# A change to a kernel

A Trainium2 kernel in Tile. Each change is traced through the code before it is run; then its result is given, and at the end why.

## The reference

~~~python
import math
import jax, jax.numpy as jnp
from jax import lax
import numpy as np
D_MODEL = 1024
BATCH = 1
SEQ = 512
DEPTH = 2
CHUNK = 64
POOL_WIDTH = D_MODEL // 2
POOL_WINDOWS = (2, 4, 8, 16)
N_POOL_GROUPS = len(POOL_WINDOWS)
POOL_GROUP = POOL_WIDTH // N_POOL_GROUPS
ATTN_WIDTH = D_MODEL - POOL_WIDTH
HEAD_DIM = 64
N_HEADS = ATTN_WIDTH // HEAD_DIM
ROPE_DIM = HEAD_DIM // 4
ROPE_THETA = 500000.0
IDX_HEADS = 8
IDX_DIM = 64
IDX_ROPE_DIM = IDX_DIM // 4
TOPK_MAX = 256
Q_BLOCK = 64
D_FF = 4 * D_MODEL
EPS = 1e-6
SPLITS = (POOL_WIDTH, ATTN_WIDTH, ATTN_WIDTH, ATTN_WIDTH, IDX_HEADS * IDX_DIM, IDX_DIM, IDX_HEADS)
IN_WIDTH = sum(SPLITS)
SPLIT_POINTS = tuple(int(v) for v in np.cumsum(SPLITS)[:-1])
kernel_name = "hymba_pool_dsa_sandwich_trunk"
def rms_norm(x, g):
    xf = x.astype(jnp.float32)
    y = xf * lax.rsqrt(jnp.mean(xf * xf, axis=-1, keepdims=True) + EPS)
    return (y * g.astype(jnp.float32)).astype(x.dtype)
def rope_partial(x, pos, rot_dim):
    half = rot_dim // 2
    inv = ROPE_THETA ** (-jnp.arange(half, dtype=jnp.float32) / half)
    ang = pos.astype(jnp.float32)[..., None] * inv
    cos = jnp.cos(ang)[:, :, None, :]
    sin = jnp.sin(ang)[:, :, None, :]
    x1 = x[..., :half].astype(jnp.float32)
    x2 = x[..., half:rot_dim].astype(jnp.float32)
    rot = jnp.concatenate([x1 * cos - x2 * sin, x2 * cos + x1 * sin], axis=-1)
    return jnp.concatenate([rot.astype(x.dtype), x[..., rot_dim:]], axis=-1)
def pool_mixer(u, w_pool, pool_scale):
    B, S, _ = u.shape
    ug = u.reshape(B, S, N_POOL_GROUPS, POOL_GROUP)
    cs = jnp.cumsum(ug.astype(jnp.float32), axis=1)
    t = jnp.arange(S)
    outs = []
    for g, w in enumerate(POOL_WINDOWS):
        c = cs[:, :, g]
        lagged = jnp.pad(c, ((0, 0), (w, 0), (0, 0)))[:, :S]
        cnt = jnp.minimum(t + 1, w).astype(jnp.float32)[None, :, None]
        outs.append((c - lagged) / cnt - ug[:, :, g].astype(jnp.float32))
    d = jnp.stack(outs, axis=2).astype(u.dtype)
    y = jnp.einsum('bsgc,gcd->bsgd', d, w_pool)
    return y.reshape(B, S, POOL_WIDTH) * pool_scale
def dsa_attention(q, k, v, iq, ik, iw, topk):
    B, S = q.shape[0], q.shape[1]
    n_blocks = S // Q_BLOCK
    key_chunk = jnp.arange(S) // CHUNK
    ik32 = ik.astype(jnp.float32)
    def block(i):
        start = i * Q_BLOCK
        qb = lax.dynamic_slice_in_dim(q, start, Q_BLOCK, axis=1)
        iqb = lax.dynamic_slice_in_dim(iq, start, Q_BLOCK, axis=1).astype(jnp.float32)
        iwb = lax.dynamic_slice_in_dim(iw, start, Q_BLOCK, axis=1).astype(jnp.float32)
        q_chunk = (start + jnp.arange(Q_BLOCK)) // CHUNK
        allowed = key_chunk[None, :] <= q_chunk[:, None]
        logits = jnp.einsum('bqhd,bsd->bqhs', iqb, ik32) * (IDX_DIM ** -0.5)
        score = jnp.einsum('bqh,bqhs->bqs', iwb, jax.nn.relu(logits))
        score = jnp.where(allowed[None], score, -jnp.inf)
        top_val, top_idx = lax.top_k(score, topk)
        valid = jnp.isfinite(top_val)
        kg = jax.vmap(lambda kk, idx: kk[idx])(k, top_idx)
        vg = jax.vmap(lambda vv, idx: vv[idx])(v, top_idx)
        s = jnp.einsum('bqhd,bqkhd->bqhk', qb.astype(jnp.float32), kg.astype(jnp.float32)) * (HEAD_DIM ** -0.5)
        s = jnp.where(valid[:, :, None, :], s, -jnp.inf)
        p = jax.nn.softmax(s, axis=-1)
        o = jnp.einsum('bqhk,bqkhd->bqhd', p, vg.astype(jnp.float32))
        return o.astype(q.dtype)
    out = lax.map(block, jnp.arange(n_blocks))
    return jnp.transpose(out, (1, 0, 2, 3, 4)).reshape(B, S, N_HEADS * HEAD_DIM)
def setup_inputs(seed: int = 0) -> dict:
    key = jax.random.key(seed)
    ks = jax.random.split(key, 12)
    f32 = jnp.float32
    def gain(k):
        return 1.0 + 0.02 * jax.random.normal(k, (DEPTH, D_MODEL), f32)
    x = jax.random.normal(ks[0], (BATCH, SEQ, D_MODEL), f32)
    positions = jnp.broadcast_to(jnp.arange(SEQ, dtype=jnp.int32)[None, :], (BATCH, SEQ)).astype(jnp.int32)
    return {
        "x": x,
        "positions": positions,
        "g_pre_mix": gain(ks[1]),
        "w_in": jax.random.normal(ks[2], (DEPTH, D_MODEL, IN_WIDTH), f32) * D_MODEL ** -0.5,
        "w_pool": jax.random.normal(ks[3], (DEPTH, N_POOL_GROUPS, POOL_GROUP, POOL_GROUP), f32) * POOL_GROUP ** -0.5,
        "pool_scale": 1.0 + 0.02 * jax.random.normal(ks[4], (DEPTH, POOL_WIDTH), f32),
        "w_out": jax.random.normal(ks[5], (DEPTH, D_MODEL, D_MODEL), f32) * D_MODEL ** -0.5,
        "g_post_mix": gain(ks[6]),
        "g_pre_ffn": gain(ks[7]),
        "w_ff1": jax.random.normal(ks[8], (DEPTH, D_MODEL, D_FF), f32) * D_MODEL ** -0.5,
        "w_ff2": jax.random.normal(ks[9], (DEPTH, D_FF, D_MODEL), f32) * D_FF ** -0.5,
        "g_post_ffn": gain(ks[10]),
    }
def reference(x, positions, g_pre_mix, w_in, w_pool, pool_scale, w_out, g_post_mix,
              g_pre_ffn, w_ff1, w_ff2, g_post_ffn):
    B, S, _ = x.shape
    topk = min(TOPK_MAX, S // 4)
    for l in range(DEPTH):
        h = rms_norm(x, g_pre_mix[l])
        proj = h @ w_in[l]
        u_pool, q, k, v, iq, ik, iw = jnp.split(proj, SPLIT_POINTS, axis=-1)
        q = rope_partial(q.reshape(B, S, N_HEADS, HEAD_DIM), positions, ROPE_DIM)
        k = rope_partial(k.reshape(B, S, N_HEADS, HEAD_DIM), positions, ROPE_DIM)
        v = v.reshape(B, S, N_HEADS, HEAD_DIM)
        iq = rope_partial(iq.reshape(B, S, IDX_HEADS, IDX_DIM), positions, IDX_ROPE_DIM)
        ik = rope_partial(ik[:, :, None, :], positions, IDX_ROPE_DIM)[:, :, 0, :]
        iw = iw * (IDX_HEADS ** -0.5)
        a_out = pool_mixer(u_pool, w_pool[l], pool_scale[l])
        b_out = dsa_attention(q, k, v, iq, ik, iw, topk)
        mix = jnp.concatenate([a_out, b_out], axis=-1) @ w_out[l]
        x = x + rms_norm(mix, g_post_mix[l])
        h = rms_norm(x, g_pre_ffn[l])
        f = jnp.square(jax.nn.relu(h @ w_ff1[l])) @ w_ff2[l]
        x = x + rms_norm(f, g_post_ffn[l])
    return x
_drawn_inputs = setup_inputs
def setup_inputs(seed=0):
    import zlib
    import numpy as np
    out = dict(_drawn_inputs(seed))
    spreads = {}
    factors = {'pool_scale': 9.402,
     'g_pre_ffn': 2.922,
     'g_post_ffn': 9.391,
     'g_pre_mix': 2.849,
     'g_post_mix': 3.01}
    for name, (base, spread) in spreads.items():
        noise = np.random.default_rng([zlib.crc32(name.encode()), seed]).standard_normal(out[name].shape)
        drawn = base * np.exp(spread * noise) if base else spread * noise
        out[name] = __import__('jax').numpy.asarray(drawn.astype(out[name].dtype))
    for name, factor in factors.items():
        out[name] = (out[name] * factor).astype(out[name].dtype)
    return out
~~~

## The kernel

This version passes the check below. Parts that the changes do not touch are left out, as marked.

~~~python
import math
from contextlib import ExitStack
import numpy as np
import concourse.bass as bass
import concourse.tile as tile
from concourse import mybir
from concourse.masks import make_identity
from concourse._compat import with_exitstack
F32 = mybir.dt.float32
F32R = mybir.dt.float32r
I32 = mybir.dt.int32
AF = mybir.ActivationFunctionType
OP = mybir.AluOpType
P = 128
S = 512
NT = S // P
D = 1024
KC = D // P
# ... lines 19 to 26 left out
WINDOWS = (2, 4, 8, 16)
IDX_W = 584
WMAX = 584
# ... lines 30 to 35 stand in the diff
def mod_2pi_pieces(value, bits, count):
    out, rest = [], value
    for _ in range(count):
        if rest == 0.0:
            out.append(0.0)
            continue
        e = math.floor(math.log2(abs(rest))) - bits + 1
        piece = round(rest / 2.0 ** e) * 2.0 ** e
        out.append(piece)
        rest -= piece
    return out
def two_pi_exact():
    from fractions import Fraction
    return 2 * Fraction(314159265358979323846264338327950288419716939937510, 10 ** 50)
def centred_pieces(power, bits, count):
    from fractions import Fraction
    tp = two_pi_exact()
    if power is None:
        rest = tp
    else:
        v = Fraction(2 ** power)
        rest = v - round(v / tp) * tp
    out = []
    for _ in range(count):
        f = abs(float(rest))
        e = math.floor(math.log2(f)) - bits + 1
        unit = Fraction(2) ** e
        piece = round(rest / unit) * unit
# ... lines 64 to 72 stand in the diff
        self.n_load = self.n_split = 0
        self.raw = {}
        self.split_engine = lambda i: "pool"
    def add(self, src, r0, nrows, c0, ncols):
        ids = []
        for r in range(r0, r0 + nrows, 2 * P):
            k = len(self.loads)
            n = min(2, (r0 + nrows - r) // P)
            self.loads.append((src, r, n, c0, ncols))
            for j in range(n):
                ids.append(len(self.chunks))
                self.chunks.append((k, j, ncols))
        return ids
    def start(self):
        for _ in range(NRAW):
            self._load()
        for _ in range(NWS):
            self._split()
    def _load(self):
        if self.n_load >= len(self.loads):
            return
        src, r, n, c0, ncols = self.loads[self.n_load]
# ... lines 95 to 108 stand in the diff
        raw = self.raw[k][:, j, :n]
# ... lines 110 to 117 stand in the diff
    def get(self, i):
        assert i < self.n_split, (i, self.n_split)
        return self.tiles[i]
    def done(self):
        self._split()
@with_exitstack
# ... lines 124 to 144 stand in the diff
        return t4p.tile([P, 1024], F32R, name=name, tag="t4")
# ... lines 146 to 161 stand in the diff
        p["idx"] = ws.add(w_in[l], 0, D, OFF_I, IDX_W)
        p["k"] = ws.add(w_in[l], 0, D, OFF_K, 512)
# ... lines 164 to 175 stand in the diff
                p["ff1", b] = ws.add(w_ff1[l], 0, D, 512 * b, 512)
            for hf in range(2):
                p["ff2", g, hf] = ws.add(w_ff2[l], 1024 * g, 1024, 512 * hf, 512)
        plan.append(p)
    gains = {}
# ... lines 181 to 187 stand in the diff
    identf = cst.tile([P, P], F32, name="identf")
    make_identity(nc, identf)
    ident = cst.tile([P, P], F32R, name="ident")
    dve.tensor_copy(ident, identf)
    neg_half = cst.tile([P, 1], F32, name="neg_half")
    pool.memset(neg_half, -0.5)
    recip = cst.tile([P, 16], F32, name="recip")
# ... lines 195 to 208 stand in the diff
        invt = cst.tile([P, 1, 8], F32, name="invt")
        for j in range(8):
            pool.memset(invt[:, 0, j:j + 1], float(inv[j]))
        shp = [P, NT, 8]
        buf = t4p.tile([P, 8, NT, 8], F32, name="ropebuf", tag="t4")
        ang, m1, m2, nn, tv, a2, a3, a4 = [buf[:, i] for i in range(8)]
        dve.tensor_tensor(ang, posf.to_broadcast(shp), invt.to_broadcast(shp), op=OP.mult)
        def nearest(dst, src, e):
            magic = 1.5 * 2.0 ** (23 + e)
            dve.tensor_scalar(dst, src, magic, None, op0=OP.add)
            dve.tensor_scalar(dst, dst, magic, None, op0=OP.subtract)
        def madd(acc, src, c):
            dve.scalar_tensor_tensor(acc, src, c, acc, op0=OP.mult, op1=OP.add)
        nearest(m1, ang, 21)
        dve.tensor_tensor(tv, ang, m1, op=OP.subtract)
        nearest(m2, tv, 11)
        dve.tensor_tensor(tv, tv, m2, op=OP.subtract)
        dve.tensor_scalar(m1, m1, 2.0 ** -21, None, op0=OP.mult)
        dve.tensor_scalar(m2, m2, 2.0 ** -11, None, op0=OP.mult)
# ... lines 228 to 243 left out
        for hf in range(2):
# ... lines 245 to 257 left out
    def pre_norm(t, gain):
# ... lines 259 to 262 left out
        rs = rstd_of([ss])
        for hf in range(2):
            c = slice(512 * hf, 512 * hf + 512)
            dve.scalar_tensor_tensor(h[:, c], xs[t][:, c], rs, gain[:, c], op0=OP.mult, op1=OP.mult)
            ps = pm("hT")
# ... lines 268 to 270 left out
            hi = A[:, 0, 4 * hf:4 * hf + 4, t * P:(t + 1) * P]
# ... lines 272 to 274 left out
    def post_norm(t, halves, gain):
        big = t8("pn").bitcast(F32)
        ss = small(2, "ss2")
        for hf in range(2):
            act.activation(big[:, 512 * hf:512 * hf + 512], halves[hf], AF.Square,
                           accum_out=ss[:, hf:hf + 1])
        rs = rstd_of([ss[:, 0:1], ss[:, 1:2]])
        for hf in range(2):
# ... lines 283 to 286 left out
    def mm3(ps, lhs, rhs, first, last):
        for i, (a, b) in enumerate(PASSES):
            pe.matmul(ps, lhs(a), rhs(b), start=first and i == 0, stop=last and i == 2)
    def tok(t):
        return slice(t * P, (t + 1) * P)
# ... lines 292 to 299 left out
    def heads_stacked(dst_hl, row, heads):
        r = row.rearrange("p (h o d) -> p h o d", o=1, d=HD)
        act.activation(dst_hl[:, :, 0:1], r, AF.Copy)
        dve.tensor_tensor(dst_hl[:, :, 1:2], r, dst_hl[:, :, 0:1].bitcast(F32), op=OP.subtract)
    def heads_doubled(dst, row, heads):
        r = row.rearrange("p (h o d) -> p h o d", o=1, d=HD).to_broadcast([P, heads, 2, HD])
        act.activation(dst[:, 0], r, AF.Copy)
        dve.tensor_tensor(dst[:, 1], r, dst[:, 0].bitcast(F32), op=OP.subtract)
    def transposed(dst, srcs, eng):
        ps = pm("tr", F32R)
        n = len(srcs)
        for j, s_ in enumerate(srcs):
            pe.transpose(ps[:, j * P:(j + 1) * P], s_, ident)
        pv = ps[:, :n * P].rearrange("p (a b) -> p a b", a=n)
        if eng == "act":
            act.activation(dst, pv, AF.Copy)
        else:
            dve.tensor_copy(dst, pv)
    def fl(ap):
        return ap.rearrange("p a b -> p (a b)")
    for t in range(NT):
        pre_norm(t, gains["pre_mix", 0])
    for l in range(DEPTH):
# ... lines 323 to 332 stand in the diff
        work, iqS = {}, {}
        score = {}
        for t in range(NT):
            n = P * (t + 1)
            banks = [psg.tile([P, 512], F32, name="pi", tag="pg")[:, :292] for _ in range(2)]
            for kc in range(KC):
                w = ws.get(p["idx"][kc])
                for hf in range(2):
                    mm3(banks[hf], lambda a: A[:, a, kc, tok(t)],
                        lambda b: w[:, b, 292 * hf:292 * hf + 292], kc == 0, kc == KC - 1)
                if t == NT - 1:
                    ws.done()
            row = t2("irow")
            act.activation(row[:, 0:292], banks[0], AF.Copy)
            act.activation(row[:, 292:576], banks[1][:, 0:284], AF.Copy)
            iw = small(8, "iw")
            act.activation(iw, banks[1][:, 284:292], AF.Copy, scale=float(np.float32(8 ** -0.5)))
            rope(row[:, :576], t, 9)
            hl = t4("ihl")
            hs = hl[:, :].rearrange("p (h a d) -> p h a d", h=8, a=2)
            heads_stacked(hs, row[:, 0:512], 8)
            ikh = t4("ikh")[:, 0:256].rearrange("p (a h o d) -> p a h o d", a=2, h=1, o=2)
            heads_doubled(ikh, row[:, 512:576], 1)
            iq = t4("iqS").rearrange("p (h n) -> p h n", h=8)
            for g in range(2):
                transposed(iq[:, 4 * g:4 * g + 4], [hl[:, (4 * g + j) * P:(4 * g + j + 1) * P] for j in range(4)],
                           "act" if g else "dve")
            transposed(ikD[:, :, tok(t)], [ikh[:, a].rearrange("p h o d -> p (h o d)") for a in range(2)], "act")
# ... lines 361 to 367 stand in the diff
                act.activation(r, ps, AF.Relu, scale=0.125)
                if h == 0:
                    dve.tensor_scalar(acc, r, iw[:, 0:1], 0.0, op0=OP.mult, op1=OP.add)
                else:
                    dve.scalar_tensor_tensor(acc, r, iw[:, h:h + 1], acc, op0=OP.mult, op1=OP.add)
            pool.memset(acc[0:64, n - 64:n], NOT_ALLOWED)
        bias = {}
        def select(t):
            n = P * (t + 1)
            acc = score[t]
            b = wkp.tile([P, n], F32, name=f"bias{t}", tag=f"bias{t}")
            bias[t] = b
            if n > TOPK:
                m8 = small(8, "m8")
                for i in range(TOPK // 8):
                    src = acc if i == 0 else b
                    dve.max(m8, src)
                    dve.match_replace(b, m8, src, REPLACED)
                dve.tensor_scalar(b, b, 2.0 * NOT_ALLOWED, None, op0=OP.is_le)
            else:
                dve.tensor_scalar(b, acc, 0.9 * NOT_ALLOWED, None, op0=OP.is_gt)
            dve.scalar_tensor_tensor(b, acc, 0.0, b, op0=OP.mult, op1=OP.is_lt)
            dve.tensor_scalar(b, b, 1.0, MASKED, op0=OP.subtract, op1=OP.mult)
        def rows_block(ids, evac):
            banks = [pg() for _ in range(NT)]
            for kc in range(KC):
                w = ws.get(ids[kc])
                for t in range(NT):
                    mm3(banks[t], lambda a: A[:, a, kc, tok(t)], lambda b: w[:, b, :512],
                        kc == 0, kc == KC - 1)
                ws.done()
            for t in range(NT):
                evac(t, banks[t])
        def evac_k(t, ps):
            row = t2("krow")[:, :512]
            act.activation(row, ps, AF.Copy)
            rope(row, t, H)
            hl = t4("khl")
            heads_stacked(hl.rearrange("p (h a d) -> p h a d", h=8, a=2), row, 8)
            for g in range(2):
                transposed(kS[:, 4 * g:4 * g + 4, tok(t)],
                           [hl[:, (4 * g + j) * P:(4 * g + j + 1) * P] for j in range(4)],
                           "act" if g else "dve")
        def evac_q(t, ps):
# ... lines 412 to 419 stand in the diff
        def evac_v(t, ps):
# ... lines 421 to 474 stand in the diff
                    st = small(4, "st")
                    dve.tensor_tensor_reduce(s, ps, bias[t], 1.0, -3.0e38, OP.add, OP.max, st[:, 0:1])
                    dve.tensor_scalar(st[:, 1:2], st[:, 0:1], -0.125, None, op0=OP.mult)
                    act.activation(s, s, AF.Exp, scale=0.125, bias=st[:, 1:2], accum_out=st[:, 2:3])
                    dve.reciprocal(st[:, 3:4], st[:, 2:3])
                    dve.tensor_scalar(s, s, st[:, 3:4], None, op0=OP.mult)
                    pt = pm("pt")
                    for c in range(nk):
                        pe.transpose(pt[:, c * P:(c + 1) * P], s[:, c * P:(c + 1) * P], identf)
# ... lines 484 to 523 stand in the diff
        facc = None
        for g in range(4):
# ... lines 526 to 553 stand in the diff
                        w = ws.get(ids[kc])
                        for j in range(4):
                            mm3(banks[j], lambda a: w[:, a, j * P:(j + 1) * P], lambda b: A[:, b, kc, :],
                                kc == 0, kc == KC - 1)
                        ws.done()
                    for j in range(4):
                        evac_f(j, banks[j], slice(0, S))
            if facc is None:
                facc = c0p.tile([P, NT, D], F32, name="facc", tag="c0")
            for hf in range(2):
                ids = p["ff2", g, hf]
                cs = slice(512 * hf, 512 * hf + 512)
                banks = [pg() for _ in range(NT)]
                last = g == 3 and hf == 1
# ... lines 568 to 574 stand in the diff
                    ws.done()
                if last:
                    for t in range(NT):
                        for c in range(4, KC):
                            step(c, t)
                            if t == NT - 1:
                                ws.done()
                for t in range(NT):
                    if g == 0:
                        act.activation(facc[:, t, cs], banks[t], AF.Copy)
                    else:
                        dve.tensor_tensor(facc[:, t, cs], banks[t], facc[:, t, cs], op=OP.add)
        for t in range(NT):
            post_norm(t, [facc[:, t, 0:512], facc[:, t, 512:1024]], gains["post_ffn", l])
# ... lines 589 to 595 stand in the diff
    import concourse.bacc as bacc
    from concourse.bass_utils import run_bass_kernel_spmd
    nc = bacc.Bacc("TRN2", target_bir_lowering=False, num_devices=1, dynamic_dma_scratch_size=1024)
    arrays, args = {}, []
    for name in _INS:
        a = np.ascontiguousarray(inputs[name])
        arrays[f"in_{name}_dram"] = a
        args.append(nc.dram_tensor(f"in_{name}_dram", a.shape, mybir.dt.from_np(a.dtype),
                                   kind="ExternalInput").ap())
    args.append(nc.dram_tensor("out_0_dram", (1, S, D), F32, kind="ExternalOutput").ap())
    with tile.TileContext(nc) as tc:
        hymba_trunk(tc, *args)
    r = run_bass_kernel_spmd(nc, [arrays], core_ids=[0])
    return r.results[0]["out_0_dram"]
~~~

## The check

Each version is built for the chip and then run in the instruction-level simulator with its race detector on. The run must end, and the outputs must be finite and agree with the reference within bounds. A version can fail by a data race, a semaphore race, a deadlock, NaN or inf, wrong values, a read of memory that it has not written, or a refusal by the build. The simulator fills memory that was never written with NaN and refuses most reads of bytes that still belong to an earlier tile. Tile gives a tile its slot at its first write; tiles of one tag take their slots in the order in which the code first writes them, while other ready work may be reordered; a deadlock over slots is found when the kernel is built.

## Change 1, to the kernel above

~~~diff
--- before.py
+++ after.py
@@ -30,6 +30,7 @@
 OFF_POOL, OFF_Q, OFF_K, OFF_V, OFF_I = 0, 512, 1024, 1536, 2048
 NWS = 8
 NRAW = 2
+OUT_ORDER = (0, 1, 2, 3, 4, 5, 6, 7)
 REPLACED = -3.0e38
 NOT_ALLOWED = -1.0e38
 MASKED = 1.0e30
@@ -64,9 +65,192 @@
         out.append(float(piece))
         rest -= piece
     return out
+class Planner:
+    LATENCY = {("pe", "pe"): 0, ("pe", "act"): 197, ("pe", "dve"): 197,
+               ("act", "act"): 34, ("act", "dve"): 152, ("act", "pe"): 377, ("act", "pool"): 170,
+               ("dve", "dve"): 127, ("dve", "act"): 128, ("dve", "pe"): 362, ("dve", "pool"): 203,
+               ("pool", "pool"): 102, ("pool", "dve"): 74, ("pool", "act"): 100, ("pool", "pe"): 309}
+    DMA_LANDS = 1600
+    CELL = 64
+    def __init__(self, nc):
+        self.nc = nc
+        self.ops = []
+        self.writer, self.readers = {}, {}
+        self.rings, self.before, self.first = {}, {}, {}
+        self.touched = {}
+    def engine(self, name, real):
+        return _Recorder(self, name, real)
+    def new_tile(self, ring, bufs, ap):
+        tiles = self.rings.setdefault(ring, [])
+        name = ap.tensor.name
+        self.before[name] = (tiles[-bufs] if len(tiles) >= bufs else None, tiles[-1] if tiles else None)
+        self.touched[name] = []
+        tiles.append(name)
+    def cells(self, ap):
+        name = ap.tensor.name
+        if name not in self.touched:
+            return None, ()
+        dims = list(ap.ap)
+        step = dims[0][0]
+        start, off = divmod(ap.offset, step) if step else (0, ap.offset)
+        rows = dims[0][1]
+        halves = (0, 1) if rows > 64 else ((1,) if start >= 64 else (0,))
+        offs = [off]
+        for st, n in dims[1:-1]:
+            offs = [o + st * i for o in offs for i in (range(n) if st else (0,))]
+        st, n = dims[-1] if len(dims) > 1 else (1, 1)
+        width = 1 + abs(st) * (n - 1)
+        out = set()
+        for o in offs:
+            for c in range(o // self.CELL, (o + width - 1) // self.CELL + 1):
+                for h in halves:
+                    out.add((name, c, h))
+        return name, out
+    def record(self, engine, cost, fn, writes, reads):
+        i = len(self.ops)
+        deps, soft = set(), set()
+        names = set()
+        for ap in list(writes) + list(reads):
+            name, _ = self.cells(ap)
+            if name is None or name in names:
+                continue
+            names.add(name)
+            if not self.touched[name]:
+                old, prev = self.before[name]
+                if old is not None:
+                    deps.update(self.touched[old])
+                    self.touched[old] = None
+                if prev is not None and self.touched[prev]:
+                    soft.add(self.touched[prev][0])
+            else:
+                soft.add(self.touched[name][0])
+            self.touched[name].append(i)
+        for ap in reads:
+            for c in self.cells(ap)[1]:
+                if c in self.writer:
+                    deps.add(self.writer[c])
+                self.readers.setdefault(c, []).append(i)
+        for ap in writes:
+            for c in self.cells(ap)[1]:
+                if c in self.writer:
+                    deps.add(self.writer[c])
+                deps.update(self.readers.get(c, ()))
+                self.writer[c] = i
+                self.readers[c] = []
+        deps.discard(i)
+        self.ops.append((engine, cost, fn, deps, soft - deps))
+    def lag(self, a, b):
+        ea, eb = self.ops[a][0], self.ops[b][0]
+        if ea == "sp":
+            return self.DMA_LANDS
+        return self.LATENCY.get((ea, eb), 150)
+    def issue(self):
+        for o in self.ops: o[2]()
+        self.planned=0
+        return
+        import heapq
+        ops = self.ops
+        n = len(ops)
+        succ = [[] for _ in range(n)]
+        missing = [0] * n
+        for i, (_, _, _, deps, soft) in enumerate(ops):
+            for d in deps:
+                succ[d].append((i, True))
+            for d in soft:
+                succ[d].append((i, False))
+            missing[i] = len(deps) + len(soft)
+        rank = [0.0] * n
+        for i in range(n - 1, -1, -1):
+            tail = 0.0
+            for j, hard in succ[i]:
+                tail = max(tail, rank[j] + (self.lag(i, j) if hard else -ops[i][1]))
+            rank[i] = ops[i][1] + tail
+        ready = [0.0] * n
+        free, waiting, able = {}, {}, {}
+        for e in {o[0] for o in ops}:
+            free[e], waiting[e], able[e] = 0.0, [], []
+        for i in range(n):
+            if not missing[i]:
+                heapq.heappush(waiting[ops[i][0]], (0.0, i))
+        left = n
+        while left:
+            best = None
+            for e in free:
+                if able[e]:
+                    t = free[e]
+                elif waiting[e]:
+                    t = max(free[e], waiting[e][0][0])
+                else:
+                    continue
+                if best is None or t < best[0]:
+                    best = (t, e)
+            t, e = best
+            while waiting[e] and waiting[e][0][0] <= t:
+                _, i = heapq.heappop(waiting[e])
+                heapq.heappush(able[e], (self.key(i, rank), i))
+            _, i = heapq.heappop(able[e])
+            end = t + ops[i][1]
+            free[e] = end
+            ops[i][2]()
+            left -= 1
+            for j, hard in succ[i]:
+                ready[j] = max(ready[j], end + self.lag(i, j) if hard else t)
+                missing[j] -= 1
+                if not missing[j]:
+                    heapq.heappush(waiting[ops[j][0]], (ready[j], j))
+        self.planned = max(free.values())
+    def key(self, i, rank):
+        return -rank[i]
+class _Ring:
+    def __init__(self, planner, pool, bufs):
+        self.planner, self.pool, self.bufs = planner, pool, bufs
+    def tile(self, shape, dtype, name, tag=None):
+        ap = self.pool.tile(shape, dtype, name=name, tag=tag or name)
+        self.planner.new_tile((id(self.pool), tag or name), self.bufs, ap)
+        return ap
+class _Recorder:
+    def __init__(self, planner, name, real):
+        self.planner, self.name, self.real = planner, name, real
+    def __getattr__(self, method):
+        def call(*args, **kw):
+            out = kw["out"] if "out" in kw else args[0]
+            writes = [out] + ([kw["accum_out"]] if kw.get("accum_out") is not None else [])
+            if method == "tensor_tensor_reduce":
+                writes.append(args[7])
+            reads = [a for k, a in list(enumerate(args))[1:] + list(kw.items())
+                     if isinstance(a, bass.AP) and k not in ("out", "accum_out") and all(a is not w for w in writes)]
+            self.planner.record(self.name, self.cost(method, args, kw, out, reads),
+                                lambda: getattr(self.real, method)(*args, **kw), writes, reads)
+        return call
+    def cost(self, method, args, kw, out, reads):
+        def free(ap):
+            return math.prod(c for _, c in list(ap.ap)[1:])
+        def psum(ap):
+            return ap.space == bass.MemoryType.PSUM
+        n = free(out)
+        scalars = sum(free(a) == 1 and n > 1 for a in reads)
+        if self.name == "pe":
+            if method == "transpose":
+                return 56 if args[1].dtype == F32R else 109
+            return max(n / 2.4 + 2.5, 107 if free(args[1]) > 64 else 56)
+        if self.name == "act":
+            accum = kw.get("accum_out") is not None
+            return (53 if any(psum(a) for a in reads[:1]) else 93) + n / 1.2 + 93 * (accum + scalars)
+        if self.name == "dve":
+            if method in ("max", "match_replace"):
+                return 70 + 1.04 * free(args[-1] if method == "max" else args[2])
+            fast = method in ("tensor_copy", "tensor_scalar") and not any(psum(a) for a in [out] + reads)
+            return 70 + (0.52 if fast else 1.04) * n + 60 * scalars
+        if self.name == "pool":
+            if method == "memset":
+                return 50
+            return (70 + 1.2 * n) if method == "tensor_scalar" else (464 if n == 1 else 50 + 2.3 * n)
+        nbytes = math.prod(c for _, c in out.ap) * 4
+        return max(450.0, nbytes / 360.0)
 class WeightStream:
-    def __init__(self, nc, raw_pool, ws_pool):
-        self.nc, self.raw_pool, self.ws_pool = nc, raw_pool, ws_pool
+    def __init__(self, engines, raw_pool, ws_pool):
+        self.act, self.dve, self.pool, self.sp = engines
+        self.raw_pool, self.ws_pool = raw_pool, ws_pool
         self.loads = []
         self.chunks = []
         self.tiles = []
@@ -95,14 +279,13 @@
         t = self.raw_pool.tile([P, 2, WMAX], F32, name="wraw")
         self.raw[self.n_load] = t
         self.n_load += 1
-        self.nc.sync.dma_start(
+        self.sp.dma_start(
             t[:, :n, :ncols],
             src[r:r + n * P, c0:c0 + ncols].rearrange("(c p) n -> p c n", p=P))
     def _split(self):
         i = self.n_split
         if i >= len(self.chunks):
             return
-        nc = self.nc
         k, j, n = self.chunks[i]
         while k >= self.n_load:
             self._load()
@@ -110,8 +293,8 @@
         w = self.ws_pool.tile([P, 2, WMAX], F32R, name="ws")
         self.tiles.append(w)
         self.n_split += 1
-        nc.scalar.activation(w[:, 0, :n], raw, AF.Copy)
-        eng = nc.vector if self.split_engine(i) == "dve" else nc.gpsimd
+        self.act.activation(w[:, 0, :n], raw, AF.Copy)
+        eng = self.dve if self.split_engine(i) == "dve" else self.pool
         eng.tensor_tensor(w[:, 1, :n], raw, w[:, 0, :n].bitcast(F32), op=OP.subtract)
         if j == self.loads[k][2] - 1:
             self._load()
@@ -124,21 +307,31 @@
 def hymba_trunk(ctx: ExitStack, tc: tile.TileContext, x, positions, g_pre_mix, w_in, w_pool,
                 pool_scale, w_out, g_post_mix, g_pre_ffn, w_ff1, w_ff2, g_post_ffn, out):
     nc = tc.nc
-    pe, act, dve, pool = nc.tensor, nc.scalar, nc.vector, nc.gpsimd
-    cst = ctx.enter_context(tc.tile_pool(name="cst", bufs=1))
-    c0p = ctx.enter_context(tc.tile_pool(name="c0p", bufs=1))
-    c1p = ctx.enter_context(tc.tile_pool(name="c1p", bufs=1))
-    c2p = ctx.enter_context(tc.tile_pool(name="c2p", bufs=1))
-    gp = ctx.enter_context(tc.tile_pool(name="gp", bufs=2))
-    rawp = ctx.enter_context(tc.tile_pool(name="rawp", bufs=NRAW))
-    wsp = ctx.enter_context(tc.tile_pool(name="wsp", bufs=NWS))
-    t8p = ctx.enter_context(tc.tile_pool(name="t8p", bufs=2))
-    t4p = ctx.enter_context(tc.tile_pool(name="t4p", bufs=4))
-    t2p = ctx.enter_context(tc.tile_pool(name="t2p", bufs=6))
-    wkp = ctx.enter_context(tc.tile_pool(name="wkp", bufs=1))
-    tiny = ctx.enter_context(tc.tile_pool(name="tiny", bufs=8))
-    psg = ctx.enter_context(tc.tile_pool(name="psg", bufs=4, space=bass.MemoryType.PSUM))
-    psm = ctx.enter_context(tc.tile_pool(name="psm", bufs=4, space=bass.MemoryType.PSUM))
+    planner = Planner(nc)
+    pe, act, dve, pool, sp = [planner.engine(n, e) for n, e in (
+        ("pe", nc.tensor), ("act", nc.scalar), ("dve", nc.vector), ("pool", nc.gpsimd), ("sp", nc.sync))]
+    ctx.enter_context(tc.manual_schedule())
+    ctx.enter_context(nc.allow_non_contiguous_dma("rows of four bytes: positions and scales"))
+    def ring(name, bufs, space=bass.MemoryType.SB):
+        return _Ring(planner, ctx.enter_context(tc.tile_pool(name=name, bufs=bufs, space=space)), bufs)
+    cst = ring("cst", 1)
+    c0p = ring("c0p", 1)
+    c1p = ring("c1p", 1)
+    c2a = ring("c2a", 1)
+    c2b = ring("c2b", 1)
+    gp = ring("gp", 2)
+    rawp = ring("rawp", NRAW)
+    wsp = ring("wsp", NWS)
+    t8p = ring("t8p", 2)
+    t4p = ring("t4p", 4)
+    mxp = ring("mxp", 1)
+    t2p = ring("t2p", 6)
+    wkp = ring("wkp", 1)
+    tiny = ring("tiny", 4)
+    psg = ring("psg", 4, space=bass.MemoryType.PSUM)
+    psm = ring("psm", 2, space=bass.MemoryType.PSUM)
+    pss = ring("pss", 1, space=bass.MemoryType.PSUM)
+    pso = ring("pso", 1, space=bass.MemoryType.PSUM)
     def t8(name):
         return t8p.tile([P, 2048], F32R, name=name, tag="t8")
     def t4(name):
@@ -146,16 +339,18 @@
     def t2(name):
         return t2p.tile([P, WMAX], F32, name=name, tag="t2")
     def small(n, name):
-        return tiny.tile([P, 8], F32, name=name, tag="tiny")[:, :n]
+        return tiny.tile([P, 8], F32, name=name, tag=name)[:, :n]
     def pg(name="pg"):
         return psg.tile([P, 512], F32, name=name, tag="pg")
     def pm(name="pm", dt=F32):
         return psm.tile([P, 512], dt, name=name, tag="pm")
+    def pq(i, name="pq"):
+        return (pso if i % 2 else pss).tile([P, 512], F32, name=name, tag="po" if i % 2 else "pq")
     xs = [cst.tile([P, D], F32, name=f"x{t}") for t in range(NT)]
     for t in range(NT):
-        nc.sync.dma_start(xs[t], x[0, t * P:(t + 1) * P, :])
+        sp.dma_start(xs[t], x[0, t * P:(t + 1) * P, :])
     A = cst.tile([P, 2, KC, S], F32R, name="A")
-    ws = WeightStream(nc, rawp, wsp)
+    ws = WeightStream((act, dve, pool, sp), rawp, wsp)
     plan = []
     for l in range(DEPTH):
         p = {}
@@ -164,12 +359,12 @@
         p["q"] = ws.add(w_in[l], 0, D, OFF_Q, 512)
         p["v"] = ws.add(w_in[l], 0, D, OFF_V, 512)
         p["pool"] = ws.add(w_in[l], 0, D, OFF_POOL, 512)
-        for pair in range(2):
+        for pair in (1, 0):
             ids = []
-            for r in range(0, D, 2 * P):
-                a = ws.add(w_out[l], r, 2 * P, 0, 512)
-                b = ws.add(w_out[l], r, 2 * P, 512, 512)
-                ids += [(a[0], b[0]), (a[1], b[1])]
+            for kc in OUT_ORDER[::2]:
+                a = ws.add(w_out[l], kc * P, 2 * P, 0, 512)
+                b = ws.add(w_out[l], kc * P, 2 * P, 512, 512)
+                ids += [(kc, a[0], b[0]), (kc + 1, a[1], b[1])]
             p["out", pair] = ids
         for g in range(4):
             for b in (2 * g, 2 * g + 1):
@@ -181,7 +376,7 @@
     def load_gain(key, src, l):
         gt = gp.tile([P, D], F32, name="gain", tag="gain")
         row = src[l:l + 1, :]
-        nc.sync.dma_start(gt, row.to_broadcast([P, D]))
+        sp.dma_start(gt, row.to_broadcast([P, D]))
         gains[key] = gt
     load_gain(("pre_mix", 0), g_pre_mix, 0)
     ws.start()
@@ -195,14 +390,12 @@
     for t in range(16):
         pool.memset(recip[:, t:t + 1], 1.0 / (t + 1))
     pscale = cst.tile([P, DEPTH, 4], F32, name="pscale")
-    with nc.allow_non_contiguous_dma("per-channel scales"):
-        nc.sync.dma_start(pscale, pool_scale.rearrange("l (g p) -> p l g", p=P))
+    sp.dma_start(pscale, pool_scale.rearrange("l (g p) -> p l g", p=P))
     cosT = cst.tile([P, NT, 16], F32, name="cosT")
     sinT = cst.tile([P, NT, 16], F32, name="sinT")
     def rope_tables():
         posi = cst.tile([P, NT], I32, name="posi")
-        with nc.allow_non_contiguous_dma("positions"):
-            nc.sync.dma_start(posi, positions.rearrange("o (t p) -> p (o t)", p=P))
+        sp.dma_start(posi, positions.rearrange("o (t p) -> p (o t)", p=P))
         posf = cst.tile([P, NT, 1], F32, name="posf")
         dve.tensor_copy(posf.rearrange("p t o -> p (t o)"), posi)
         inv = (np.float64(ROPE_THETA) ** (-np.arange(8) / 8.0)).astype(np.float32)
@@ -323,10 +516,10 @@
         p = plan[l]
         kS = c0p.tile([P, H, S], F32R, name="kS", tag="c0")
         ikD = c1p.tile([P, 2, S], F32R, name="ikD", tag="c1")
-        qrow = c2p.tile([P, NT, 512], F32, name="qrow", tag="c2")
+        qrow = c2a.tile([P, NT, 512], F32, name="qrow", tag="c2a")
         wp = cst.tile([P, 2, 4, P], F32R, name=f"wp{l}", tag="wp")
         wpr = t2("wpr")[:, :512]
-        nc.sync.dma_start(wpr.rearrange("p (g n) -> p g n", g=4), w_pool[l].rearrange("g p n -> p g n"))
+        sp.dma_start(wpr.rearrange("p (g n) -> p g n", g=4), w_pool[l].rearrange("g p n -> p g n"))
         act.activation(wp[:, 0], wpr.rearrange("p (g n) -> p g n", g=4), AF.Copy)
         pool.tensor_tensor(wp[:, 1], wpr.rearrange("p (g n) -> p g n", g=4), wp[:, 0].bitcast(F32),
                            op=OP.subtract)
@@ -361,7 +554,7 @@
             acc = wkp.tile([P, n], F32, name=f"sc{t}", tag=f"sc{t}")
             score[t] = acc
             for h in range(H):
-                ps = pm("lg")[:, :n]
+                ps = pq(h, "lg")[:, :n]
                 for a in range(2):
                     pe.matmul(ps, iq[:, h], ikD[:, a, :n], start=a == 0, stop=a == 1)
                 r = t2("relu")[:, :n]
@@ -412,8 +605,7 @@
             act.activation(qrow[:, t], ps, AF.Copy)
             rope(qrow[:, t], t, H)
         rows_block(p["k"], evac_k)
-        select(0)
-        select(1)
+        select(3)
         rows_block(p["q"], evac_q)
         select(2)
         vS = c1p.tile([P, 2, NT, 512], F32R, name="vS", tag="c1")
@@ -421,54 +613,29 @@
             act.activation(vS[:, 0, t], ps, AF.Copy)
             dve.tensor_tensor(vS[:, 1, t], ps, vS[:, 0, t].bitcast(F32), op=OP.subtract)
         rows_block(p["v"], evac_v)
-        select(3)
-        banks = [pg() for _ in range(4)]
-        for kc in range(KC):
-            w = ws.get(p["pool"][kc])
-            for g in range(4):
-                mm3(banks[g], lambda a: w[:, a, g * P:(g + 1) * P], lambda b: A[:, b, kc, :],
-                    kc == 0, kc == KC - 1)
-            ws.done()
-        for g in range(4):
-            win = WINDOWS[g]
-            u = t2("u")
-            pool.memset(u[:, 0:16], 0.0)
-            act.activation(u[:, 16:528], banks[g], AF.Copy)
-            cur, lag = u, 1
-            while lag < win:
-                lo = 16 - (win - 2 * lag)
-                nxt = t2("win")
-                pool.tensor_tensor(nxt[:, lo:528], cur[:, lo:528], cur[:, lo - lag:528 - lag], op=OP.add)
-                cur, lag = nxt, 2 * lag
-            d = t2("d")
-            dve.scalar_tensor_tensor(d[:, 0:512], cur[:, 16:528], 1.0 / win, u[:, 16:528],
-                                     op0=OP.mult, op1=OP.subtract)
-            e = small(8, "edge") if win <= 8 else t2("edge")
-            dve.tensor_tensor(e[:, :win - 1], cur[:, 16:16 + win - 1], recip[:, :win - 1], op=OP.mult)
-            dve.tensor_tensor(d[:, 0:win - 1], e[:, :win - 1], u[:, 16:16 + win - 1], op=OP.subtract)
-            dh = t4("dh").rearrange("p (a n) -> p a n", a=2)
-            act.activation(dh[:, 0], d[:, 0:512], AF.Copy)
-            pool.tensor_tensor(dh[:, 1], d[:, 0:512], dh[:, 0].bitcast(F32), op=OP.subtract)
-            ps = pm("mix")
-            mm3(ps, lambda a: wp[:, a, g, :], lambda b: dh[:, b, :], True, True)
-            sc = pscale[:, l, g:g + 1]
-            act.activation(A[:, 0, g, :], ps, AF.Copy, scale=sc)
-            dve.scalar_tensor_tensor(A[:, 1, g, :], ps, sc, A[:, 0, g, :].bitcast(F32),
-                                     op0=OP.mult, op1=OP.subtract)
+        select(1)
+        select(0)
+        early = c2b.tile([P, 2, 4, 2 * P], F32R, name="early", tag="c2b")
+        def mixed(a, c, t, rows=slice(0, P)):
+            if c >= 4 and t >= 2:
+                return early[rows, a, c - 4, tok(t - 2)]
+            return A[rows, a, c, tok(t)]
         def attention(t):
             nk = t + 1
             n = P * nk
-            qd = t8("qd").rearrange("p (a h n) -> p a h n", a=2, h=8)
-            heads_doubled(qd.rearrange("p a h (o d) -> p a h o d", o=2), qrow[:, t], 8)
-            qT = [t4("qT").rearrange("p (a h n) -> p a h n", a=2, h=4) for _ in range(2)]
+            qT = []
             for g in range(2):
+                qd = t4("qd").rearrange("p (a h n) -> p a h n", a=2, h=4)
+                heads_doubled(qd.rearrange("p a h (o d) -> p a h o d", o=2),
+                              qrow[:, t, 256 * g:256 * g + 256], 4)
+                qT.append(t4("qT").rearrange("p (a h n) -> p a h n", a=2, h=4))
                 for a in range(2):
-                    transposed(qT[g][:, a], [qd[:, a, 4 * g + j] for j in range(4)], "act" if a else "dve")
+                    transposed(qT[g][:, a], [qd[:, a, j] for j in range(4)], "act" if a else "dve")
             for hp in range(4):
                 pT = t8("pT").rearrange("p (a c b n) -> p a c b n", a=2, c=4, b=2)
                 for b in range(2):
                     h = 2 * hp + b
-                    ps = pm("s")[:, :n]
+                    ps = pq(0, "s")[:, :n]
                     for a in range(2):
                         pe.matmul(ps, qT[h // 4][:, a, h % 4], kS[:, h, :n], start=a == 0, stop=a == 1)
                     s = t2("s")[:, :n]
@@ -484,40 +651,79 @@
                     pv = pt[:, :n].rearrange("p (c n) -> p c n", c=nk)
                     act.activation(pT[:, 0, :nk, b], pv, AF.Copy)
                     dve.tensor_tensor(pT[:, 1, :nk, b], pv, pT[:, 0, :nk, b].bitcast(F32), op=OP.subtract)
-                po = pm("po")[:, :256]
+                po = pq(1, "po")[:, :256]
                 for c in range(nk):
                     mm3(po, lambda a: vS[:, a, c, hp * P:(hp + 1) * P], lambda b: fl(pT[:, b, c]),
                         c == 0, c == nk - 1)
                 for b in range(2):
                     rs = slice(64 * b, 64 * b + 64)
                     src = po[rs, b * P:(b + 1) * P]
-                    hi = A[rs, 0, 4 + hp, tok(t)]
+                    hi = mixed(0, 4 + hp, t, rs)
                     act.activation(hi, src, AF.Copy)
-                    dve.tensor_tensor(A[rs, 1, 4 + hp, tok(t)], src, hi.bitcast(F32), op=OP.subtract)
+                    dve.tensor_tensor(mixed(1, 4 + hp, t, rs), src, hi.bitcast(F32), op=OP.subtract)
+        mix_engine = dve
+        def pooling_mixer():
+            for g in range(4):
+                win = WINDOWS[g]
+                bank = pg("pool")
+                for kc in range(KC):
+                    w = ws.get(p["pool"][kc])
+                    mm3(bank, lambda a: w[:, a, g * P:(g + 1) * P], lambda b: A[:, b, kc, :],
+                        kc == 0, kc == KC - 1)
+                    if g == 3:
+                        ws.done()
+                mx = mxp.tile([P, 3, 544], F32, name="mx", tag="mx")
+                u, spare = mx[:, 0], [mx[:, 1], mx[:, 2]]
+                pool.memset(u[:, 0:16], 0.0)
+                act.activation(u[:, 16:528], bank, AF.Copy)
+                cur, lag = u, 1
+                while lag < win:
+                    lo = 16 - (win - 2 * lag)
+                    nxt = spare.pop(0)
+                    if cur is not u:
+                        spare.append(cur)
+                    mix_engine.tensor_tensor(nxt[:, lo:528], cur[:, lo:528], cur[:, lo - lag:528 - lag], op=OP.add)
+                    cur, lag = nxt, 2 * lag
+                d = spare[0]
+                dve.scalar_tensor_tensor(d[:, 0:512], cur[:, 16:528], 1.0 / win, u[:, 16:528],
+                                         op0=OP.mult, op1=OP.subtract)
+                e = u[:, 528:544]
+                dve.tensor_tensor(e[:, :win - 1], cur[:, 16:16 + win - 1], recip[:, :win - 1], op=OP.mult)
+                dve.tensor_tensor(d[:, 0:win - 1], e[:, :win - 1], u[:, 16:16 + win - 1], op=OP.subtract)
+                dh = mxp.tile([P, 2, 512], F32R, name="dh", tag="dh")
+                act.activation(dh[:, 0], d[:, 0:512], AF.Copy)
+                pool.tensor_tensor(dh[:, 1], d[:, 0:512], dh[:, 0].bitcast(F32), op=OP.subtract)
+                ps = pg("mix")
+                mm3(ps, lambda a: wp[:, a, g, :], lambda b: dh[:, b], True, True)
+                sc = pscale[:, l, g:g + 1]
+                act.activation(A[:, 0, g, :], ps, AF.Copy, scale=sc)
+                dve.scalar_tensor_tensor(A[:, 1, g, :], ps, sc, A[:, 0, g, :].bitcast(F32),
+                                         op0=OP.mult, op1=OP.subtract)
         load_gain(("post_mix", l), g_post_mix, l)
         load_gain(("pre_ffn", l), g_pre_ffn, l)
         def out_pair(pair):
             ids = p["out", pair]
             tt = (2 * pair, 2 * pair + 1)
             banks = [[pg() for _ in range(2)] for _ in tt]
-            for kc in range(KC):
+            for n, (kc, *halves) in enumerate(ids):
                 for i, t in enumerate(tt):
                     for hf in range(2):
-                        w = ws.get(ids[kc][hf])
-                        mm3(banks[i][hf], lambda a: A[:, a, kc, tok(t)], lambda b: w[:, b, :512],
-                            kc == 0, kc == KC - 1)
-                if kc % 2 == 1:
+                        w = ws.get(halves[hf])
+                        mm3(banks[i][hf], lambda a: mixed(a, kc, t), lambda b: w[:, b, :512],
+                            n == 0, n == KC - 1)
+                if n % 2 == 1:
                     for _ in range(4):
                         ws.done()
             for i, t in enumerate(tt):
                 post_norm(t, banks[i], gains["post_mix", l])
                 pre_norm(t, gains["pre_ffn", l])
+        attention(3)
+        pooling_mixer()
+        attention(2)
+        attention(1)
         attention(0)
-        attention(1)
+        out_pair(1)
         out_pair(0)
-        attention(2)
-        attention(3)
-        out_pair(1)
         load_gain(("post_ffn", l), g_post_ffn, l)
         if l + 1 < DEPTH:
             load_gain(("pre_mix", l + 1), g_pre_mix, l + 1)
@@ -526,28 +732,31 @@
             f1 = []
             for bi in range(2):
                 blk = 2 * g + bi
-                f = (c1p if bi == 0 else c2p).tile([P, 2, 4, S], F32R, name="f1", tag="c1" if bi == 0 else "c2")
+                if bi == 0:
+                    f = [c2a.tile([P, 4, S], F32R, name="f1h", tag="c2a"), c2b.tile([P, 4, S], F32R, name="f1l", tag="c2b")]
+                else:
+                    f = c1p.tile([P, 2, 4, S], F32R, name="f1", tag="c1")
+                    f = [f[:, 0], f[:, 1]]
                 f1.append(f)
                 ids = p["ff1", blk]
                 def evac_f(j, ps, cols):
                     r = t2("fr")[:, :ps.shape[1]]
                     act.activation(r, ps, AF.Relu)
                     dve.tensor_tensor(r, r, r, op=OP.mult)
-                    act.activation(f[:, 0, j, cols], r, AF.Copy)
-                    pool.tensor_tensor(f[:, 1, j, cols], r, f[:, 0, j, cols].bitcast(F32), op=OP.subtract)
+                    act.activation(f[0][:, j, cols], r, AF.Copy)
+                    pool.tensor_tensor(f[1][:, j, cols], r, f[0][:, j, cols].bitcast(F32), op=OP.subtract)
                 if blk == 0:
-                    for tp in range(2):
+                    for tp in (1, 0):
                         cols = slice(256 * tp, 256 * tp + 256)
-                        banks = [pm("pf") for _ in range(4)]
-                        for kc in range(KC):
-                            w = ws.get(ids[kc])
-                            for j in range(4):
-                                mm3(banks[j][:, :256], lambda a: w[:, a, j * P:(j + 1) * P],
+                        for j in range(4):
+                            bank = pq(j, "pf")[:, :256]
+                            for kc in range(KC):
+                                w = ws.get(ids[kc])
+                                mm3(bank, lambda a: w[:, a, j * P:(j + 1) * P],
                                     lambda b: A[:, b, kc, cols], kc == 0, kc == KC - 1)
-                            if tp == 1:
-                                ws.done()
-                        for j in range(4):
-                            evac_f(j, banks[j][:, :256], cols)
+                                if tp == 0 and j == 3:
+                                    ws.done()
+                            evac_f(j, bank, cols)
                 else:
                     banks = [pg() for _ in range(4)]
                     for kc in range(KC):
@@ -568,7 +777,7 @@
                 def step(c, t):
                     w = ws.get(ids[c])
                     f = f1[c // 4]
-                    mm3(banks[t], lambda a: f[:, a, c % 4, tok(t)], lambda b: w[:, b, :512], c == 0, c == KC - 1)
+                    mm3(banks[t], lambda a: f[a][:, c % 4, tok(t)], lambda b: w[:, b, :512], c == 0, c == KC - 1)
                 for c in range(4 if last else KC):
                     for t in range(NT):
                         step(c, t)
@@ -589,7 +798,8 @@
             if l + 1 < DEPTH:
                 pre_norm(t, gains["pre_mix", l + 1])
             else:
-                nc.sync.dma_start(out[0, tok(t), :], xs[t])
+                sp.dma_start(out[0, tok(t), :], xs[t])
+    planner.issue()
 _INS = ["x", "positions", "g_pre_mix", "w_in", "w_pool", "pool_scale", "w_out", "g_post_mix",
         "g_pre_ffn", "w_ff1", "w_ff2", "g_post_ffn"]
 def kernel(**inputs):
~~~

### Trace

1. Inventory of the diff, in order.
   - `OUT_ORDER` is added.
   - `Planner`, `_Ring` and `_Recorder` are added. Every engine call is recorded, and `issue()` replays the calls.
   - `WeightStream` takes recorders.
   - Pools: c2 becomes c2a and c2b, `mxp` is new, tiny tags are per name with 4 bufs, and PSUM is psg 4, psm 2, pss 1, pso 1.
   - `p["out", pair]` is planned pair 1 first, as triples.
   - `qrow` moves to c2a and the index logits to `pq`. The selects are reordered.
   - The pooling block becomes `pooling_mixer`, run after `attention(3)`. `early` and `mixed` are new, and `qd` is split into two t4 tiles.
   - `out_pair` runs 1, then 0. `f1` is split over c2a/c2b or c1, and ff1 block 0 is looped per `j`.
   - `planner.issue()` comes last.

2. In what order are instructions issued? `for o in self.ops: o[2]()` is followed by `return`, so the heap code is dead and the stream is the recording order. Each closure holds its own `args` and `kw`, because `call` makes a new frame per call. The `lhs(a)` lambdas in `mm3` are evaluated at recording. `make_identity(nc, identf)` bypasses the recorder and is therefore issued first, ahead of `dve.tensor_copy(ident, identf)`. The order closes as program order.

3. Do the recorder's indices hold? `tensor_tensor_reduce` has its accumulator at `args[7]`, counting s, ps, bias, 1.0, -3.0e38, add, max, st: index 7 is right. `match_replace` costs `args[2]`, which is src. `transpose` reads `args[1].dtype`, which is the source. DRAM names fall out through `return None, ()`. These close.

4. `self.touched[old] = None` would break recording if a retired tile were touched again. Rings by hand:
   - t4 in the index phase has hl, ikh, iq per `t`. At t=1 hl takes the slot of `ropebuf`, and ikh takes that of the t=0 hl, which is finished.
   - t4 in attention has qd, qT, qd, qT: exactly four, with qT[0] live through head 3, qT[1] to the end, and no further t4 tile until the next call.
   - t8 has pT with two slots, one live at a time.
   - psm tiles (tr, pt, hT) are drained straight away.
   - gp: `pre_ffn` takes the slot of `pre_mix`, whose norms are over, and `post_ffn` takes that of `post_mix` after both out pairs.
   - c2b: `early` is last read in `out_pair(1)`, before `f1l` is written. c2a: `qrow` is last read in `attention(0)`.
   - No late touch turns up.

5. PSUM banks: 4+2+1+1 = 8, which is the whole memory. `pq` gives even indices to pss and odd ones to pso, and each bank is evacuated before its next tile. Closed.

6. SBUF bytes per partition. The cst tiles that are printed come to about 55008. c0, c1 and c2a+c2b are 16384 each, giving 104160. gp 8192, raw 9344 and ws 37376 give 159072. t8 and t4 give 191840. mxp is 6528+4096, giving 202464. t2 is 14016, giving 216480. wkp is 10240, giving 226720. Each tiny name costs 4 x 32 = 128. Against 229376 less the 1024 scratch, about 228,200 usable, there is room for 11 names. Four are printed (iw, m8, st, ss2); the others sit in omitted lines, so the sum is tight but shows no overflow.

7. Weight slots. Start gives `n_split` = 8, and idx, k, q, v add 32 dones, giving 40. The pool chunks are ids 32 to 39, so `get(39)` passes. `ws.done()` runs only at `g == 3`, after that chunk's last use. The out chunks go a0, a1, b0, b1 with four dones at odd `n`, and 16 chunks per pair in planned order 1, 0 match the call order. ff1 block 0 keeps 8 chunks until `tp == 0 and j == 3`. No stall.

8. Who still reads A while the mixers overwrite it? `attention(3)` writes chunks 4 to 7 of t=3 through `mixed`, where `c >= 4 and t >= 2` selects `early`. A is untouched there, so the pooling projection still sees the normalised input in chunks 4 to 7. `attention(2)` also goes to `early`. `attention(1)` and `attention(0)` write A after pooling. This half of the hazard is closed.

9. Pooling chunks 0 to 3 are the other half. The earlier block filled four banks over all kc before its second loop wrote A. The new loop is `for g in range(4)`, with `bank = pg("pool")`, eight kc reads `lambda b: A[:, b, kc, :]`, and at the end of the same trip `act.activation(A[:, 0, g, :], ps, AF.Copy, scale=sc)` plus the dve write of `A[:, 1, g, :]`.
   - g=0: kc 0..7 read the true transposed h, and then both planes of A chunk 0 become the mixer output of group 0.
   - g=1: kc=0 reads `A[:, b, 0, :]`, now pooled output times pool_scale, as h features 0..127. Only kc 1..7 are right.
   - g=3: kc 0, 1 and 2 are all mixer outputs, 384 of 1024 features.

10. Does anything restore or divert it? `mixed` returns A for c < 4, there is no copy of A, and `dh` and `mx` hold only the current group. Tile follows the write and then the read as a plain ordered dependency, so no race arises: the later matmul correctly waits for the wrong data. Could the matmuls of g=1 have been issued before the write? By step 2 the order is the recorded one, so no.

11. Size of the error. pool_scale is about 9.4 and g_pre_mix about 2.85, so the substituted features are as large as h or larger and unrelated to it. Groups 1, 2 and 3 of the pooled output (384 of 1024 mix inputs) are plainly wrong at every token, and feed w_out, the post norm with gain near 3, and layer 2. No rounding bound would absorb that. The values stay finite: sums, products and norms, and in layer 2 a softmax that subtracts its row maximum.

12. Remaining places. The `spare` rotation at win=16 ends with cur in mx2 and d in mx1, which are disjoint. The edge area `u[:, 528:544]` holds up to 15 values and is written before it is read. In `out_pair(1)` the pre norm writes columns 256..511 while `out_pair(0)` reads 0..255. These are clean.

13. Weighing: the build and the run should complete, with the tight SBUF sum as the only build doubt. The overwrite of A chunk g inside the g loop is certain on every schedule and should give finite outputs far from the reference.

Verdict before the run: it gives wrong values (chance of passing: 3 in 100).

### Result

The version gave wrong values.

~~~text
output 0 (1, 512, 1024): relative error 1.232e+00 (under 2e-2 is asked for); farthest at (0, 126, 1011): -64.7393798828125 for 14.360569953918457
~~~

## Trying a fix

Step 9 found this fault; output 0's relative error of 1.232e+00 against 2e-2 is its consequence. `pooling_mixer` must finish every group's `A` reads before any group's `A` write. The four `psg` banks can hold all projections, so no copy is needed. No other printed loop repeats the slip.

~~~diff
--- before.py
+++ after.py
@@ -664,17 +664,18 @@
         mix_engine = dve
         def pooling_mixer():
+            banks = [pg("pool") for _ in range(4)]
             for g in range(4):
-                win = WINDOWS[g]
-                bank = pg("pool")
                 for kc in range(KC):
                     w = ws.get(p["pool"][kc])
-                    mm3(bank, lambda a: w[:, a, g * P:(g + 1) * P], lambda b: A[:, b, kc, :],
+                    mm3(banks[g], lambda a: w[:, a, g * P:(g + 1) * P], lambda b: A[:, b, kc, :],
                         kc == 0, kc == KC - 1)
                     if g == 3:
                         ws.done()
+            for g in range(4):
+                win = WINDOWS[g]
                 mx = mxp.tile([P, 3, 544], F32, name="mx", tag="mx")
                 u, spare = mx[:, 0], [mx[:, 1], mx[:, 2]]
                 pool.memset(u[:, 0:16], 0.0)
-                act.activation(u[:, 16:528], bank, AF.Copy)
+                act.activation(u[:, 16:528], banks[g], AF.Copy)
                 cur, lag = u, 1
                 while lag < win:
~~~

All 32 projection trips now precede the first `A` write, so every group reads the normalised input. The four `pool` tiles fill `psg`; when each `mix` tile is first written, its own group's bank is already copied into `u`, so a slot is free and no slot cycle forms. Weight counts and SBUF totals do not change. The remaining risk is a second wrong value hidden by the first; the attention, output and feed-forward orders show none. Chance of passing: 93 in 100.

The patched version passed the check.

The run confirms that reading `A` in full before any group writes it removes the wrong values; it does not test the slot forecast on other schedules, and the patched version was not run on a chip. The patch cures the fault. It gives up the one-bank-per-trip fusion: the four projections now hold all `psg` slots, and the first `mix` matmul follows all of them. No other printed place needs mending.

## Why change 1 failed

The deciding rule comes from the code: each part of a projection input must have been read by every output group before that part is overwritten in place. The patch finishes all reads of `A` first, which is sufficient but stricter than the rule: chunk 0 of `A`, for example, may be overwritten once all four groups have read chunk 0. Before the change, the pooling block filled four banks over all kc and only then started the loop that wrote `A`.

Dependency tracking keeps the write and the later read in order but cannot tell which data the read wanted. A chip executing the failing order would compute the same wrong projection.

The trace in hindsight. Step 9 decided it, by running g=0, 1 and 3 against the write at the end of each trip. Steps 10 and 11 supported it by excluding a copy, a diversion or a race, and by sizing the error. Step 11 is false in one detail, "at every token": at token 0 `cur` equals `u` and `recip` is 1, so `d` is zero in every group, with the fault or without it. The pooled output is wrong only from token 1 on. The counts in steps 6 and 7 recompute: 226720 bytes, room for 11 tiny names, and `n_split` of 40. Step 6 rested on left-out lines for the remaining tiny names; the first result settles that doubt, since the build and run completed. No second fault was named, and the pass of the patched version showed none.

To carry over. When a loop over output groups is fused so that each trip both reads a whole shared input and overwrites one slice of it, run the second trip by hand and check whose data that slice holds.
